# A change to a kernel

A Trainium2 kernel in raw Bass. Each change is traced through the code before it is run; then its result is given, and at the end why.

## The inputs

From the reference program:

~~~python
D_MODEL = 1024
BATCH = 1
SEQ = 2048
DEPTH = 1
N_MIXERS = 4
BLOCK = 128
EPS = 1e-6
SB_HEADS = 16
SB_HEAD_DIM = D_MODEL // SB_HEADS
SB_WIDTH = SB_HEADS * SB_HEAD_DIM
GM_WIDTH = 2 * D_MODEL
GM_CHUNK = 128
GM_GROUPS = 16
CV_WIDTH = 2 * D_MODEL
CV_KERNEL = 31
FX_HEADS = 16
FX_HEAD_DIM = D_MODEL // FX_HEADS
FX_WIDTH = FX_HEADS * FX_HEAD_DIM
kernel_name = "hybrid_sb_gmlp_conv_fox_trunk"
_drawn_inputs = setup_inputs
def setup_inputs(seed: int = 0) -> dict:
    key = jax.random.key(seed)
    ks = iter(jax.random.split(key, 32))
    nA, nB, nC, nD = _layer_counts()
    f32 = jnp.float32
    def nrm(shape, scale):
        return jax.random.normal(next(ks), shape, f32) * scale
    def gain(n, width):
        return 1.0 + nrm((n, width), 0.02)
    d_in = D_MODEL ** -0.5
    return {
        "x": nrm((BATCH, SEQ, D_MODEL), 1.0),
        "a_norm": gain(nA, D_MODEL),
        "a_w_in": nrm((nA, D_MODEL, 4 * SB_WIDTH), d_in),
        "a_w_out": nrm((nA, SB_WIDTH, D_MODEL), SB_WIDTH ** -0.5),
        "b_norm": gain(nB, D_MODEL),
        "b_w_in": nrm((nB, D_MODEL, 3 * GM_WIDTH), d_in),
        "b_v_ln_g": gain(nB, GM_WIDTH),
        "b_v_ln_b": nrm((nB, GM_WIDTH), 0.02),
        "b_w_s": nrm((nB, GM_GROUPS, GM_CHUNK, GM_CHUNK), GM_CHUNK ** -0.5),
        "b_b_s": 1.0 + nrm((nB, GM_GROUPS, GM_CHUNK), 0.1),
        "b_w_out": nrm((nB, GM_WIDTH, D_MODEL), GM_WIDTH ** -0.5),
        "c_norm": gain(nC, D_MODEL),
        "c_w_in": nrm((nC, D_MODEL, 3 * CV_WIDTH), d_in),
        "c_conv_w": nrm((nC, CV_KERNEL, CV_WIDTH), CV_KERNEL ** -0.5),
        "c_conv_b": nrm((nC, CV_WIDTH), 0.02),
        "c_ln_g": gain(nC, CV_WIDTH),
        "c_ln_b": nrm((nC, CV_WIDTH), 0.02),
        "c_w_out": nrm((nC, CV_WIDTH, D_MODEL), CV_WIDTH ** -0.5),
        "d_norm": gain(nD, D_MODEL),
        "d_w_in": nrm((nD, D_MODEL, 4 * FX_WIDTH + FX_HEADS), d_in),
        "d_b_f": 3.0 + nrm((nD, FX_HEADS), 0.5),
        "d_w_out": nrm((nD, FX_WIDTH, D_MODEL), FX_WIDTH ** -0.5),
        "final_norm": 1.0 + nrm((D_MODEL,), 0.02),
    }
def setup_inputs(seed=0):
    import zlib
    import numpy as np
    out = dict(_drawn_inputs(seed))
    spreads = {}
    factors = {'a_norm': 4.658, 'final_norm': 2.825}
    for name, (base, spread) in spreads.items():
        noise = np.random.default_rng([zlib.crc32(name.encode()), seed]).standard_normal(out[name].shape)
        drawn = base * np.exp(spread * noise) if base else spread * noise
        out[name] = __import__('jax').numpy.asarray(drawn.astype(out[name].dtype))
    for name, factor in factors.items():
        out[name] = (out[name] * factor).astype(out[name].dtype)
    return out
~~~

## The kernel

This version passes the check below. Parts that the changes do not touch are left out, as marked.

~~~python
import concourse.bass as bass
from concourse import mybir
from contextlib import ExitStack
F32 = mybir.dt.float32
F32R = mybir.dt.float32r
BF16 = mybir.dt.bfloat16
ALU = mybir.AluOpType
ACT = mybir.ActivationFunctionType
P = 128
S = 2048
D = 1024
H = 16
DH = D // H
KT = D // P
NB = S // P
CH = 512
NC = S // CH
CB = CH // P
# ... lines 19 to 21 left out
HH = H // 2
GB = 2
GT = GB * P
SCRATCH = 1024
KB = 1024
AT_IDENT = SCRATCH + 128
AT_HT_HI = AT_IDENT + 512
AT_HT_LO = AT_HT_HI + 64 * KB
# ... lines 30 to 36 stand in the diff
AT_OST = BASE + 80 * KB
AT_A = BASE + 84 * KB
AT_B = BASE + 86 * KB
AT_MASK = BASE + 88 * KB
AT_VT = BASE + 90 * KB
AT_SMALL = AT_VT + 512
AT_WV = [(BASE, BASE + 16 * KB), (BASE + 32 * KB, BASE + 48 * KB)]
AT_XT = [BASE + 64 * KB, BASE + 68 * KB, BASE + 72 * KB]
# ... lines 45 to 60 left out
def place(nc, name, shape, dt, offset):
    return nc.alloc_sbuf_tensor_at(name, shape, dt, offset=offset)
def as_f32(ap):
    return ap.bitcast(F32)
QPM = 3 * KT
LAST_G = KT - 2
# ... lines 67 to 73 left out
def projection_groups():
# ... lines 75 to 82 left out
    first, last = number["g", LAST_G], number["g", KT - 1]
# ... lines 84 to 87 left out
NG = len(GROUPS)
# ... lines 89 to 95 left out
GATES_STORED = low_stores(NG - 1)
def column_tile_index(tile):
    kind, pair = tile
    return {"q": 0, "k": KT, "g": 2 * KT}[kind] + pair
# ... lines 100 to 109 stand in the diff
LEAD_FILL = 6
FILL_NUM, FILL_DEN = 6688, 2000
def filled(n):
    made = BEFORE * QPM + LEAD_FILL * min(n + 1 + LEAD_SCORES, LEAD_SCORES)
    return min(made + max(n + 1, 0) * FILL_NUM // FILL_DEN, NG * QPM)
def done_step(g):
    n = -LEAD_SCORES - 1
    while filled(n) < (g + 1) * QPM:
        n += 1
    return n
DONE = [done_step(g) for g in range(NG)]
LOAD_W = {DONE[FINAL_G[t - 2]] + 1: t for t in range(2, NT)}
HI_W = {n + 5: t for n, t in LOAD_W.items()}
LO_W = {n + 7: t for n, t in LOAD_W.items()}
GROUPS_DONE = {n: [g for g in range(BEFORE, NG) if DONE[g] == n] for n in range(-LEAD_SCORES, NS + 8)}
LOW_LAG = 4
MADE_LOW = {n: [g for g in range(BEFORE, NG) if DONE[g] + (LOW_LAG if BEFORE + 3 <= g < NG - 2 else 2) == n]
            for n in range(-LEAD_SCORES, NS + 12)}
WO_FROM = [DONE[GROUP_OF["g", KT - 1, c]] + 1 for c in range(2)]
WO_AT = {WO_FROM[k // (KT // 2)] + k % (KT // 2): k for k in range(KT)}
WO_HIGH_AT = {n + 6: k for n, k in WO_AT.items()}
# ... lines 131 to 133 left out
PAIR_DIF = each_head((-14, -11, -7, 0))
PAIR_HI = each_head((-12, -9, -5, 2))
PAIR_LO = each_head((-10, -7, -3, 4))
TG = S // GT
OUTM = GB * 2 * QPM
RG = len(AT_SLOT)
RX = len(AT_XAGAIN)
SHORT_FROM = DONE[GROUP_OF["g", KT - 1, 2]] + 1
LAST_K_FROM = NS - HS + 4 * CB + 3
REST_FROM = DONE[NG - 1] + 1
PIECE = 2
PIECES = KT // PIECE
PIECE_STEP = [SHORT_FROM + 8, SHORT_FROM + 11, SHORT_FROM + 14, LAST_K_FROM + 4] + [REST_FROM + at for at in (6, 7, 8, 10)]
LAST_PIECE_STEP = PIECE_STEP[-1] + 4
SUM_AT = {n: i for i, n in enumerate(PIECE_STEP)}
GATE_AT = {n + 2: i for i, n in enumerate(PIECE_STEP)}
LOW_AT = {n + 4: i for i, n in enumerate(PIECE_STEP)}
OUT_FROM = REST_FROM
OUT_FILL = 6
def out_filled(n):
    return min(max(n + 1 - OUT_FROM, 0) * OUT_FILL, OUTM)
def score_cols(m):
    _, c, j, r = STEPS[m]
    return r * P if j == c else 0
# ... lines 158 to 160 left out
def turn_width(m):
    _, c, j, _ = STEPS[m]
    return (sigma_block(m) + 1) * P if j == c else CH
def chunk_end(m):
    h, c, j, r = STEPS[m]
    return NC * h + c if j == NC - 1 and r == CB - 1 else None
def inside(m):
    return 0 <= m < NS
# ... lines 169 to 181 left out
def all_stages(nc, x, xT, a_norm, w_v, w_qkg, w_out, wo_low_parts, v_dram, qk_hi, qk_lo, g_dram, o_hi, o_lo,
                         final_norm, out):
    with ExitStack() as ctx:
        def sem(name):
            return ctx.enter_context(nc.semaphore(name))
        def sems(name, count):
            return [sem(f"{name}{n}") for n in range(count)]
        ident = place(nc, "ident", [P, P], F32, AT_IDENT)
# ... lines 190 to 203 left out
        zeros = place(nc, "zeros", [H, DH], F32, AT_SMALL + 352)
        none = place(nc, "zeros_first", [H, DH], F32, AT_SMALL + 608)
        v_first = place(nc, "v_first_rows", [NB, D], F32, AT_VFIRST)
        w_hi = [place(nc, f"w_hi{b}", [P, KT, P], F32R, AT_W[b][0]) for b in range(2)]
        w_lo = [place(nc, f"w_lo{b}", [P, KT, P], F32R, AT_W[b][1]) for b in range(2)]
# ... lines 209 to 217 stand in the diff
        rt_lo = [place(nc, f"r_turned_lo{n}", [P, CH], F32R, AT_RT + 4 * KB * n + 2 * KB) for n in range(RT)]
        o_st = [place(nc, f"o_stage{n}", [P, CH], F32, AT_OST + 2 * KB * n) for n in range(RO)]
        unbroken = place(nc, "unbroken", [P, CH], F32, AT_MASK)
        vT = place(nc, "v_first_T", [P, KT, NB], F32, AT_VT)
# ... lines 222 to 224 left out
        stage_raw = [place(nc, f"w_out_raw{n}", [P, D], F32, at[0]) for n, at in enumerate(AT_WSTAGE)]
# ... lines 226 to 229 left out
        gt = [place(nc, f"gate{n}", [P, KT, GT], F32, at[2]) for n, at in enumerate(AT_SLOT)]
        m_hi = [place(nc, f"gated_hi{n}", [P, KT, GT], F32R, at[1]) for n, at in enumerate(AT_SLOT)]
        m_lo = [place(nc, f"gated_lo{n}", [P, KT, GT], F32R, at[2]) for n, at in enumerate(AT_SLOT)]
        xy = [place(nc, f"x_again{n}", [P, D], F32, at) for n, at in enumerate(AT_XAGAIN)]
        norm_row = place(nc, "final_norm_row", [P, D], F32, AT_NORM_ROW)
        junk2 = place(nc, "square_junk2", [P, D], BF16, AT_JUNK2)
        stat2 = place(nc, "stat2", [P, RX, 4], F32, AT_STAT2)
        last_sums = place(nc, "last_block_sums", [P, 4], F32, AT_STAT2 + 128)
# ... lines 238 to 244 stand in the diff
        v_ps = p_ps + [t_ps[2], o_ps]
        y_ps = [p_ps, z_ps, t_ps[:2], [t_ps[2], o_ps]]
        s_ident = sem("ident_ready")
# ... lines 248 to 286 left out
        s_k = sems("k_chunk_loaded", NC)
        s_q = sems("q_chunk_loaded", 2)
        s_const = sem("constants_ready")
        s_z = sem("scores_ready")
# ... lines 291 to 296 stand in the diff
        s_o = sem("o_ready")
        s_ost = sem("o_evacuated")
        s_woraw = sems("w_out_raw_loaded", RW)
# ... lines 300 to 305 left out
        s_oout = sems("o_stored", RO)
# ... lines 307 to 334 left out
        LAST = NB - 1
# ... lines 336 to 344 left out
        def half(f):
            return slice(f * KT // 2, (f + 1) * KT // 2)
        def quarter(q):
            return slice(2 * q, 2 * q + 2)
        def loads_of_xT(n):
# ... lines 350 to 355 stand in the diff
            if h and j == NC - 1:
                eng.wait_ge(s_o, NC * h)
        with nc.Block() as block:
            @block.sync
            def _(sp):
# ... lines 361 to 374 left out
                def load_pair(h, j):
# ... lines 376 to 378 left out
                    blocks = slice(j * CB, (j + 1) * CB)
                    sp.dma_start(va[d % 2][:], v_dram[h, 0:P, blocks, :]).then_inc(s_va[d % 2], 16)
                    sp.dma_start(vb[d % 2][:], v_dram[h, 1:P + 1, blocks, :]).then_inc(s_va[d % 2], 16)
# ... lines 382 to 391 left out
                def store_out_weight(k):
                    rows = slice(k * P, (k + 1) * P)
                    sp.wait_ge(s_wolo, k + 1)
                    sp.dma_start(wo_low_parts[rows, :], as_f32(stage_lo[k % RW][:])).then_inc(s_wost[k % RW], 16)
# ... lines 396 to 398 left out
                def load_k(h, j):
                    sp.wait_ge(s_ghi, high_stores(GROUP_OF["k", h // 2, j]))
                    sp.wait_ge(s_gst, low_stores(GROUP_OF["k", h // 2, j]))
# ... lines 402 to 409 stand in the diff
                    before = (h, c - 2) if c >= 2 else (h - 1, c + 2)
# ... lines 411 to 419 stand in the diff
                    rows, cols = slice(k.start * P, k.stop * P), slice(t * GT, (t + 1) * GT)
                    for tile, src in ((oa, o_hi), (ob, o_lo), (gt, g_dram)):
                        sp.dma_start(tile[t % RG][:, k, :], src[rows, cols].rearrange("(k p) t -> p k t", p=P)).then_inc(loaded, 16)
# ... lines 423 to 436 left out
                sp.dma_start(xt[2][:, half(0), :], xT[2][:, half(0), :]).then_inc(s_xThalf, 16)
                sp.dma_start(xt[2][:, half(1), :], xT[2][:, half(1), :]).then_inc(s_xT[2], 16)
# ... lines 439 to 474 left out
                for n in range(-LEAD_SCORES, NS):
# ... lines 476 to 483 left out
                    h, at = (n + HS // 2) // HS, (n + HS // 2) % HS - HS // 2
# ... lines 485 to 500 left out
                    if n in WO_AT:
# ... lines 502 to 504 left out
                        rows = slice(k * P, (k + 1) * P)
                        sp.dma_start(wo_raw[:, k, :], w_out[rows, :]).then_inc(s_woagain[k], 16)
                        sp.dma_start(as_f32(wo_lo[:, k, :]), wo_low_parts[rows, :]).then_inc(s_wolow, 16)
# ... lines 508 to 515 stand in the diff
                            load_xy(b)
                    if n == LAST_K_FROM:
                        sp.wait_ge(s_gst, low_stores(GROUP_OF["g", KT - 1, 0]))
                        chunk_stored(0)
                        load_group(0, slice(LAST_G, KT), s_first)
                    if n == REST_FROM:
                        sp.wait_ge(s_p, NG)
                        load_group(1, slice(0, KT), s_in[1])
                        sp.dma_start(norm_row[:], final_norm.rearrange("(a n) -> a n", a=1).to_broadcast([P, D])).then_inc(s_nrow, 16)
                    if n == NS - 2:
                        sp.wait_ge(s_z, NS)
# ... lines 527 to 529 left out
                    if n == NS - 1:
                        sp.wait_ge(s_t, NS)
                        load_group(3, slice(0, KT), s_in[3])
                sp.wait_ge(s_o, H * NC)
# ... lines 534 to 546 left out
                sp.dma_start(out[LAST * P:(LAST + 1) * P, CH:D], xy[(LAST + 1) % RX][:, CH:D]).then_inc(s_laststored, 16)
# ... lines 548 to 551 left out
            def _(pool):
# ... lines 553 to 561 left out
                for t in range(NT):
                    pool.wait_ge(s_wraw[t % 2], 16 * (t // 2 + 1))
                    for k in range(KT):
                        last = nc.gpsimd.tensor_scalar(w_raw[t % 2][:, k, :], w_raw[t % 2][:, k, :], norm_col[:, k:k + 1], None, ALU.mult)
                    last.then_inc(s_wnormed, 1)
            @block.tensor
            def _(pe):
# ... lines 569 to 572 left out
                def products(v, ks):
                    f, (c, tok) = v // NB, block_of(v % NB)
                    for k in ks:
                        for n, (a, b) in enumerate(((hT_hi, wv_hi[f]), (hT_hi, wv_lo[f]), (hT_lo, wv_hi[f]))):
                            last = nc.tensor.matmul(v_ps[v % len(v_ps)][:], a[:, c, k, tok], b[:, k, :],
# ... lines 578 to 582 left out
                for q in range(KT // 2):
                    for v in range(2):
# ... lines 585 to 588 left out
                        for k in range(2 * q, 2 * q + 2):
                            if v == 0:
                                pe.wait_ge(s_wvlo, k + 1)
                            last = products(v, [k])
                        if q == KT // 2 - 1:
                            last.then_inc(s_v, 1)
# ... lines 595 to 609 left out
                def project(start, stop):
                    for i in range(start, stop):
                        g, n = i // QPM, i % QPM
                        t, c = GROUPS[g]
                        if n == 0:
                            if g == FIRST_G[t]:
                                pe.wait_ge(s_wlo, t + 1)
                            if t < 2:
                                pe.wait_ge(s_hlo, NB + (c + 1) * CB)
                            if g < RP:
                                pe.wait_ge(s_vst, 2 * NB - RP + g + 1)
                            else:
                                pe.wait_ge(s_plo, g - RP + 1)
                        k, (a, b) = n // 3, ((w_hi, hT_hi), (w_hi, hT_lo), (w_lo, hT_hi))[n % 3]
                        last = nc.tensor.matmul(p_ps[g % RP][:], a[t % 2][:, k, :], b[:, c, k, :],
                                                start=(n == 0), stop=(n == QPM - 1))
                        if n == QPM - 1:
# ... lines 627 to 653 stand in the diff
                    w = turn_width(m)
                    if c == 0 and r == 0:
                        pe.wait_ge(s_dlo, NC * h + j + 1)
                    begin, end = j == c and r == 0, j == NC - 1 and r == CB - 1
                    if begin and NC * h + c:
                        pe.wait_ge(s_ost, NC * h + c)
                    pe.wait_ge(s_lo, m + 1)
# ... lines 661 to 667 stand in the diff
                def put_out(start, stop):
                    for i in range(start, stop):
                        t, half, m = i // OUTM, i // QPM, i % QPM
                        n, f, k = half // 2, half % 2, m // 3
# ... lines 672 to 685 left out
                        if m == 0 and n == 2:
                            pe.wait_ge(s_u, NS)
                        if m == 0 and n == len(y_ps):
                            pe.wait_ge(s_ost, H * NC)
# ... lines 690 to 692 left out
                        tok = slice(n % GB * P, (n % GB + 1) * P)
                        last = nc.tensor.matmul(y_banks(n)[f][:], a[t % RG][:, k, tok], b[:, k, f * CH:(f + 1) * CH],
                                                start=(m == 0), stop=(m == QPM - 1))
                        if m == QPM - 1:
                            last.then_inc(s_y, 1)
                project(0, filled(-LEAD_SCORES - 1))
                pe.wait_ge(s_vfirst, 16)
# ... lines 700 to 716 stand in the diff
                    for k in range(KT):
                        for n, (a, b) in enumerate(((m_hi, wo_hi), (m_hi, wo_lo), (m_lo, wo_hi))):
                            last = nc.tensor.matmul(bank[:, 0:cols.stop - cols.start],
                                                    a[(TG - 1) % RG][:, k, (GB - 1) * P:GB * P], b[:, k, cols],
                                                    start=(k == 0 and n == 0), stop=(k == KT - 1 and n == 2))
                    last.then_inc(s_y, 1)
            @block.scalar
            def _(act):
# ... lines 725 to 732 left out
                def h_hi(n):
# ... lines 734 to 739 left out
                    nc.scalar.activation(hT_hi[:, c, :, tok], xt[n % 3][:], ACT.Copy).then_inc(s_hhi, 1)
                def first_hi(b, q):
                    c, tok = block_of(b)
                    act.wait_ge(s_xTq[b][q], 16)
                    nc.scalar.activation(hT_hi[:, c, quarter(q), tok], xt[b][:, quarter(q), :],
                                         ACT.Copy).then_inc(s_hhi if q == KT // 2 - 1 else s_qhi, 1)
# ... lines 746 to 753 left out
                def empty_v(v):
# ... lines 755 to 762 left out
                    rows = vst[v % 2][:].rearrange("p (h n) -> p h n", h=HH)
# ... lines 764 to 766 left out
                def dv_hi(h, j):
                    d = NC * h + j
                    act.wait_ge(s_dif, d + 1)
                    dv_free(act, h, j)
                    nc.scalar.activation(dv_head[:, j * CB:(j + 1) * CB, 0:DH], va[d % 2][:], ACT.Copy).then_inc(s_dhi, 1)
                def weight_hi(t):
                    act.wait_ge(s_wnormed, t + 1)
                    nc.scalar.activation(w_hi[t % 2][:], w_raw[t % 2][:], ACT.Copy).then_inc(s_whi, 1)
                def made_high(g):
                    kind = TILES[GROUPS[g][0]][0]
                    act.wait_ge(s_p, g + 1)
                    if g:
                        act.wait_ge(s_plo, g)
                        act.wait_ge(s_ghi, high_stores(g - 1))
                    if kind == "g":
                        nc.scalar.activation(as_f32(made_hi[:]), p_ps[g % RP][:], ACT.Sigmoid).then_inc(s_phi, 1)
                    else:
                        nc.scalar.activation(made_hi[:], p_ps[g % RP][:], ACT.Copy).then_inc(s_phi, 1)
# ... lines 785 to 789 left out
                def store_high(g):
                    kind, rows, cols = made_place(g)
                    if kind != "g":
                        act.wait_ge(s_phi, g + 1)
                        act.dma_start(qk_hi[rows, cols], as_f32(made_hi[:])).then_inc(s_ghi, 16)
                def store_low(g):
                    kind, rows, cols = made_place(g)
                    act.wait_ge(s_plo, g + 1)
                    act.dma_start((g_dram if kind == "g" else qk_lo)[rows, cols], as_f32(made_lo[:])).then_inc(s_gst, 16)
                def out_weight_hi(k):
                    act.wait_ge(s_woraw[k % RW], 16 * (k // RW + 1))
                    nc.scalar.activation(stage_hi[k % RW][:], stage_raw[k % RW][:], ACT.Copy).then_inc(s_wohi, 1)
                def out_weight_high(k):
                    act.wait_ge(s_woagain[k], 16)
                    nc.scalar.activation(wo_hi[:, k, :], wo_raw[:, k, :], ACT.Copy).then_inc(s_woparts, 1)
                def stick(m):
                    w = CH - score_cols(m)
                    act.wait_ge(s_z, m + 1)
# ... lines 808 to 816 stand in the diff
                        act.wait_ge(s_oout[e % RO], 32 * (e // RO))
                    nc.scalar.activation(o_st[e % RO][:], o_ps[:], ACT.Copy).then_inc(s_ost, 1)
                def store_o(e):
                    h, c = e // NC, e % NC
                    rows, cols = slice(h * DH, (h + 1) * DH), slice(c * CH, (c + 1) * CH)
                    act.wait_ge(s_ost, e + 1)
                    act.dma_start(o_hi[rows, cols], o_st[e % RO][0:DH, :]).then_inc(s_oout[e % RO], 16)
                    act.dma_start(o_lo[rows, cols], o_st[e % RO][DH:P, :]).then_inc(s_oout[e % RO], 16)
                def piece_start(i):
                    t, k = i // PIECES, piece_ks(i)
                    act.wait_ge(s_psum, i + 1)
                    for j in range(k.start, k.stop):
                        for b in range(GB):
                            part = oa[t][:, j, b * P:(b + 1) * P]
                            first = t * GB + b
                            last = nc.scalar.activation(part, part, ACT.Identity, bias=vT[:, j, first:first + 1])
                    last.then_inc(s_pstart, 1)
                def piece_high(i):
                    t, k = i // PIECES, piece_ks(i)
                    act.wait_ge(s_pgated, i + 1)
                    nc.scalar.activation(m_hi[t][:, k, :], oa[t][:, k, :], ACT.Copy).then_inc(s_phigh, 1)
                def gated_high(t):
                    act.wait_ge(s_gated, t - 1)
                    nc.scalar.activation(m_hi[t % RG][:], oa[t % RG][:], ACT.Copy).then_inc(s_mhi, 1)
# ... lines 841 to 893 left out
                dv_hi(0, 0)
                dv_hi(0, 1)
                for g in range(2, BEFORE):
                    made_high(g)
                    store_high(g)
                    store_low(g)
                act.wait_ge(s_vturned, 1)
# ... lines 901 to 932 stand in the diff
                    for b in range(GB):
                        finish(GB * (t - 1) + b)
                for n in range(GB * (TG - 1), NB - 1):
# ... lines 936 to 938 left out
            def _(dve):
# ... lines 940 to 952 left out
                def h_lo(n):
                    c, tok = block_of(n % NB)
                    dve.wait_ge(s_hhi, n + 1)
                    nc.vector.tensor_tensor(hT_lo[:, c, :, tok], xt[n % 3][:], as_f32(hT_hi[:, c, :, tok]),
                                            ALU.subtract).then_inc(s_hlo, 1)
                def first_lo(b, q):
                    c, tok = block_of(b)
                    last = q == KT // 2 - 1
                    dve.wait_ge(s_hhi if last else s_qhi, b + 1 if last else 2 * q + b + 1)
                    nc.vector.tensor_tensor(hT_lo[:, c, quarter(q), tok], xt[b][:, quarter(q), :],
                                            as_f32(hT_hi[:, c, quarter(q), tok]), ALU.subtract).then_inc(s_hlo if last else s_qlo, 1)
# ... lines 964 to 972 left out
                def dif(h, j):
                    d = NC * h + j
                    dve.wait_ge(s_va[d % 2], 32 * (d // 2 + 1))
                    nc.vector.tensor_tensor(va[d % 2][:], vb[d % 2][:], va[d % 2][:], ALU.subtract).then_inc(s_dif, 1)
                def dv_low(h, j):
                    d = NC * h + j
                    dve.wait_ge(s_dhi, d + 1)
                    blocks = slice(j * CB, (j + 1) * CB)
                    nc.vector.tensor_tensor(dv_head[:, blocks, DH:P], va[d % 2][:], as_f32(dv_head[:, blocks, 0:DH]),
                                            ALU.subtract).then_inc(s_dlo, 1)
                def out_weight_lo(k):
                    dve.wait_ge(s_wohi, k + 1)
                    nc.vector.tensor_tensor(stage_lo[k % RW][:], stage_raw[k % RW][:], as_f32(stage_hi[k % RW][:]),
                                            ALU.subtract).then_inc(s_wolo, 1)
                def weight_lo(t):
                    dve.wait_ge(s_whi, t + 1)
                    nc.vector.tensor_tensor(w_lo[t % 2][:], w_raw[t % 2][:], as_f32(w_hi[t % 2][:]), ALU.subtract).then_inc(s_wlo, 1)
                def made_low(g):
                    kind = TILES[GROUPS[g][0]][0]
                    dve.wait_ge(s_phi, g + 1)
                    if g:
                        dve.wait_ge(s_gst, low_stores(g - 1))
                    if kind == "g":
                        nc.vector.tensor_tensor(as_f32(made_lo[:]), p_ps[g % RP][:], as_f32(made_hi[:]), ALU.mult).then_inc(s_plo, 1)
                    else:
                        nc.vector.tensor_tensor(made_lo[:], p_ps[g % RP][:], as_f32(made_hi[:]), ALU.subtract).then_inc(s_plo, 1)
                def scan(m):
                    _, c, j, r = STEPS[m]
                    u = u_t[(m // CB) % RU][r][:, 0:CH - score_cols(m)]
                    start, other, op = 1.0, unbroken[:, 0:CH - score_cols(m)], ALU.max
                    if j != c:
                        other, op = u, ALU.min
                        w = CH - score_cols(m - CB)
                        start = u_t[(m // CB - 1) % RU][r][:, w - 1:w]
                        dve.wait_ge(s_r, m - CB + 1)
# ... lines 1008 to 1017 stand in the diff
                    if i == PIECES - 1:
                        dve.wait_ge(s_first, 48)
                    nc.vector.tensor_tensor(oa[t][:, k, :], oa[t][:, k, :], ob[t][:, k, :], ALU.add).then_inc(s_psum, 1)
                def piece_gate(i):
                    t, k = i // PIECES, piece_ks(i)
                    dve.wait_ge(s_pstart, i + 1)
                    nc.vector.tensor_tensor(oa[t][:, k, :], oa[t][:, k, :], gt[t][:, k, :], ALU.mult).then_inc(s_pgated, 1)
                def piece_low(i):
                    t, k = i // PIECES, piece_ks(i)
                    dve.wait_ge(s_phigh, i + 1)
                    nc.vector.tensor_tensor(m_lo[t][:, k, :], oa[t][:, k, :], as_f32(m_hi[t][:, k, :]), ALU.subtract).then_inc(s_plow, 1)
                def group_start(t):
# ... lines 1030 to 1032 left out
                    blocks = oa[t % RG][:].rearrange("p k (b t) -> p k b t", t=P)
                    start_v = vT[:, :, t * GB:(t + 1) * GB].unsqueeze(3).to_broadcast([P, KT, GB, P])
                    nc.vector.tensor_tensor(blocks, blocks, start_v, ALU.add).then_inc(s_start, 1)
# ... lines 1036 to 1038 left out
                def gated_low(t):
                    dve.wait_ge(s_mhi, t - 1)
                    nc.vector.tensor_tensor(m_lo[t % RG][:], oa[t % RG][:], as_f32(m_hi[t % RG][:]), ALU.subtract).then_inc(s_mlo, 1)
                def residual(n, f):
                    if f == 0:
                        dve.wait_ge(s_xy[n % RX], 16 * (n // RX + 1))
                    dve.wait_ge(s_y, 2 * n + f + 1)
                    cols = slice(f * CH, (f + 1) * CH)
                    nc.vector.tensor_tensor(xy[n % RX][:, cols], y_banks(n)[f][:], xy[n % RX][:, cols], ALU.add).then_inc(s_res, 1)
# ... lines 1048 to 1054 left out
                def last_block():
                    here, scaled_y = xy[LAST % RX], xy[(LAST + 1) % RX]
# ... lines 1057 to 1080 left out
                    for f in range(2):
                        cols = slice(f * CH, (f + 1) * CH)
                        nc.vector.tensor_scalar(scaled_y[:, cols], scaled_y[:, cols], st[:, 3:4], st[:, 0:1], ALU.mult, ALU.mult).then_inc(s_out, 1)
# ... lines 1084 to 1109 left out
                made_low(0)
                made_low(1)
                dif(0, 0)
                dif(0, 1)
                dv_low(0, 0)
                dv_low(0, 1)
# ... lines 1116 to 1143 stand in the diff
                        group_start(t + 1)
                        gated(t + 1)
                    for n in range(GB * (t - 1), GB * t):
                        if n:
                            residual(n, 0)
                            residual(n, 1)
# ... lines 1150 to 1157 left out
def stick_breaking_layer(nc, x, xT, a_norm, w_v, w_qkg, w_out, final_norm, out):
# ... lines 1159 to 1161 left out
    qk_hi = scratch("qk_hi_cols", [2 * D, S], F32)
    qk_lo = scratch("qk_lo_cols", [2 * D, S], F32)
# ... lines 1164 to 1191 left out
~~~

## The check

Each version is built for the chip and then run in the instruction-level simulator with its race detector on. The run must end, and the outputs must be finite and agree with the reference within bounds. A version can fail by a data race, a semaphore race, a deadlock, NaN or inf, wrong values, a read of memory that it has not written, or a refusal by the build. The simulator fills memory that was never written with NaN and refuses most reads of bytes that still belong to an earlier tile. The race detector takes semaphore waits and drains, with what follows from them, as order. Queue order serves between TensorE's matmuls and transposes, except in the row-tile case below; on another engine it does not order a compute instruction's write after an earlier compute instruction's read, whatever the distance. It also counts as data races, when nothing orders them, two engines on one PSUM bank and 32-partition quadrant, reads included; two matmuls from different row tiles of one tiling mode into one bank and quadrant; and two Pool instructions in which different Q7 cores both read or both write the same 16 partitions, the cores being counted from each operand's start partition. A wait on an engine's compute instruction covers its earlier compute instructions. Most reads of SBUF or PSUM bytes last written under another tensor's name are refused, padding included.

## Change 1, to the kernel above

~~~diff
--- before.py
+++ after.py
@@ -30,7 +30,7 @@
 BASE = AT_HT_LO + 64 * KB
 AT_W = [(BASE + 8 * KB * b, BASE + 8 * KB * b + 4 * KB) for b in range(2)]
 AT_Y = BASE + 16 * KB
-AT_X = BASE + 24 * KB
+AT_Q = [BASE + 82 * KB, BASE + 92 * KB]
 AT_U = BASE + 32 * KB
 AT_RT = BASE + 56 * KB
 AT_DV = BASE + 68 * KB
@@ -100,10 +100,12 @@
 STEPS = [(h, c, j, r) for h in range(H) for c in range(NC) for j in range(c, NC) for r in range(CB)]
 HS = len(STEPS) // H
 NS = len(STEPS)
-LEAD_SCORES = 9
+PAIR = 2
+LEAD_SCORES = 10
 LEAD_TURN = 2
-LEAD_SCAN = 6
-RU, RZ, RT, RO, RP = 3, 2, 3, 2, 2
+LEAD_SCAN = 8
+RU, RZ, RT, RO, RP = 3, 2, 3, 1, 2
+HALF = P // 2
 TURN_AFTER = 4
 WARM = 9
 BEFORE = 5
@@ -209,9 +211,10 @@
         w_raw = [place(nc, f"w_raw{b}", [P, KT, P], F32, AT_W[b][1]) for b in range(2)]
         made_hi = place(nc, "made_hi", [P, CH], F32R, AT_A)
         made_lo = place(nc, "made_lo", [P, CH], F32R, AT_B)
-        k_parts = place(nc, "k_parts", [P, S], F32R, AT_Y)
-        q_parts = [place(nc, f"q_parts{n}", [P, CH], F32R, AT_X + 4 * KB * n) for n in range(2)]
-        q_swapped = [place(nc, f"q_swapped{n}", [P, CH], F32R, AT_X + 4 * KB * n + 2 * KB) for n in range(2)]
+        k_hi = place(nc, "k_hi_twice", [P, S], F32R, AT_Y)
+        k_lo = place(nc, "k_lo_twice", [P, S], F32R, AT_Y + 8 * KB)
+        q_hi = [place(nc, f"q_hi{n}", [P, CH // 2], F32R, at) for n, at in enumerate(AT_Q)]
+        q_lo = [place(nc, f"q_lo{n}", [P, CH // 2], F32R, at + KB) for n, at in enumerate(AT_Q)]
         dv_head = place(nc, "dv_head", [P, NB, P], F32R, AT_DV)
         u_t = [[place(nc, f"u{n}_{r}", [P, CH], F32, AT_U + 2 * KB * (CB * n + r)) for r in range(CB)] for n in range(RU)]
         rt_hi = [place(nc, f"r_turned_hi{n}", [P, CH], F32R, AT_RT + 4 * KB * n) for n in range(RT)]
@@ -238,7 +241,8 @@
         def pb(name):
             return ctx.enter_context(nc.psum_tensor(name, [P, CH], F32))
         z_ps = [pb(f"z_ps{n}") for n in range(RZ)]
-        t_ps = [pb(f"turn_ps{n}") for n in range(RT)]
+        turn_ps = ctx.enter_context(nc.psum_tensor("turn_ps", [P, 2, CH], F32))
+        t_ps = [turn_ps[:, 0, :], turn_ps[:, 1, :], pb("spare_ps")]
         o_ps = pb("o_ps")
         p_ps = [pb(f"proj_ps{n}") for n in range(RP)]
         row_ps = z_ps + t_ps[:2]
@@ -291,6 +295,7 @@
         s_u = sem("u_ready")
         s_r = sem("scan_ready")
         s_t = sem("turned")
+        s_w = sem("first_of_pair_weighed")
         s_hi = sem("r_hi_ready")
         s_lo = sem("r_lo_ready")
         s_dvused = sem("dv_chunk_used")
@@ -350,6 +355,12 @@
             return n // 3 + (1 if n % 3 == 2 else 0)
         def v_stored(eng, v):
             eng.wait_ge(s_vout[v % 2], sum(32 if n % NB else 16 for n in range(v % 2, v + 1, 2)))
+        def turned(m):
+            blocks = turn_width(m) // P
+            at = m % PAIR * PAIR * P
+            return turn_ps[:, :, at:at + blocks * HALF].rearrange("p half (t n) -> p half t n", n=HALF)
+        def by_halves(tile, m):
+            return tile[:, 0:turn_width(m)].rearrange("p (t half n) -> p half t n", half=2, n=HALF)
         def dv_free(eng, h, j):
             if h and j < NC - 1:
                 eng.wait_ge(s_dvused, (NC - 1) * (h - 1) + j + 1)
@@ -402,8 +413,9 @@
                     if h:
                         sp.wait_ge(s_z, STEPS.index((h - 1, j, j, CB - 1)) + 1)
                     rows, cols = slice(D + h * DH, D + (h + 1) * DH), slice(j * CH, (j + 1) * CH)
-                    sp.dma_start(as_f32(k_parts[0:DH, cols]), qk_hi[rows, cols]).then_inc(s_k[j], 16)
-                    sp.dma_start(as_f32(k_parts[DH:P, cols]), qk_lo[rows, cols]).then_inc(s_k[j], 16)
+                    for tile, src in ((k_hi, qk_hi), (k_lo, qk_lo)):
+                        sp.dma_start(as_f32(tile[0:HALF, cols]), src[rows, cols]).then_inc(s_k[j], 16)
+                        sp.dma_start(as_f32(tile[HALF:P, cols]), src[rows, cols]).then_inc(s_k[j], 16)
                 def load_q(h, c):
                     sp.wait_ge(s_ghi, high_stores(GROUP_OF["q", h // 2, c]))
                     sp.wait_ge(s_gst, low_stores(GROUP_OF["q", h // 2, c]))
@@ -411,9 +423,11 @@
                     if before[0] >= 0:
                         sp.wait_ge(s_z, STEPS.index((*before, NC - 1, CB - 1)) + 1)
                     rows, cols = slice(h * DH, (h + 1) * DH), slice(c * CH, (c + 1) * CH)
-                    for tile, top, bottom in ((q_parts, qk_hi, qk_lo), (q_swapped, qk_lo, qk_hi)):
-                        sp.dma_start(as_f32(tile[c % 2][0:DH, :]), top[rows, cols]).then_inc(s_q[c % 2], 16)
-                        sp.dma_start(as_f32(tile[c % 2][DH:P, :]), bottom[rows, cols]).then_inc(s_q[c % 2], 16)
+                    for tile, src in ((q_hi, qk_hi), (q_lo, qk_lo)):
+                        blocks = src[rows, cols].rearrange("p (i two t) -> p two i t", two=PAIR, t=P)
+                        for odd in range(PAIR):
+                            here = as_f32(tile[c % 2][odd * HALF:(odd + 1) * HALF, :]).rearrange("p (i t) -> p i t", t=P)
+                            sp.dma_start(here, blocks[:, odd]).then_inc(s_q[c % 2], 16)
                 def chunk_stored(c):
                     sp.wait_ge(s_oout[c % RO], 32 * ((NC * (H - 1) + c) // RO + 1))
                 def load_group(t, k, loaded):
@@ -508,8 +522,7 @@
                     if n == SHORT_FROM:
                         sp.wait_ge(s_p, GROUP_OF["g", KT - 1, 2] + 1)
                         sp.wait_ge(s_gst, low_stores(GROUP_OF["g", LAST_G - 1, NC - 1]))
-                        for par in range(2):
-                            sp.wait_ge(s_oout[par], 32 * 2 * LAST_G * NC // 2)
+                        sp.wait_ge(s_oout[0], 32 * 2 * LAST_G * NC)
                         load_group(0, slice(0, LAST_G), s_in[0])
                     if n == SHORT_FROM + 2:
                         for b in range(2):
@@ -627,27 +640,36 @@
                             last.then_inc(s_p, 1)
                 def scores(m):
                     h, c, j, r = STEPS[m]
-                    lo = score_cols(m)
                     if c == 0 and r == 0:
-                        pe.wait_ge(s_k[j], 32 * (h + 1))
+                        pe.wait_ge(s_k[j], 64 * (h + 1))
                     if j == c and r == 0:
                         pe.wait_ge(s_q[c % 2], 64 * (2 * h + c // 2 + 1))
                     if m >= RZ:
-                        pe.wait_ge(s_u, m - RZ + 1)
-                    tau = slice(r * P, (r + 1) * P)
-                    sig = slice(j * CH + lo, (j + 1) * CH)
-                    out = z_ps[m % RZ][:, 0:CH - lo]
-                    nc.tensor.matmul(out, q_parts[c % 2][:, tau], k_parts[:, sig], start=True, stop=False)
-                    nc.tensor.matmul(out, q_swapped[c % 2][:, tau], k_parts[:, sig], start=False, stop=True).then_inc(s_z, 1)
+                        pe.wait_ge(s_u, m - RZ + PAIR)
+                    tau = slice(r // PAIR * P, (r // PAIR + 1) * P)
+                    for n, (a, b) in enumerate(((q_hi, k_hi), (q_lo, k_hi), (q_hi, k_lo))):
+                        for odd in range(PAIR):
+                            rows = slice(odd * HALF, (odd + 1) * HALF)
+                            lo = score_cols(m + odd)
+                            sig = slice(j * CH + lo, (j + 1) * CH)
+                            last = nc.tensor.matmul(z_ps[(m + odd) % RZ][:, 0:CH - lo], a[c % 2][rows, tau], b[rows, sig],
+                                                    start=(n == 0), stop=(n == 2))
+                            if n == 2:
+                                last.then_inc(s_z, 1)
                 def turn(m):
                     _, c, j, _ = STEPS[m]
                     r = sigma_block(m)
                     unit = (m // CB) % RU
                     pe.wait_ge(s_r, m - m % CB + CB)
+                    if m and m % PAIR == 0:
+                        pe.wait_ge(s_lo, m)
                     for t in range(turn_width(m) // P):
                         lo = t * P if j == c else 0
-                        last = nc.tensor.transpose(t_ps[m % RT][:, t * P:(t + 1) * P],
-                                                   u_t[unit][t][:, r * P - lo:(r + 1) * P - lo], ident[:])
+                        for half in range(2):
+                            rows = slice(half * HALF, (half + 1) * HALF)
+                            at = m % PAIR * PAIR * P + t * HALF
+                            last = nc.tensor.transpose(turn_ps[:, half, at:at + HALF],
+                                                       u_t[unit][t][rows, r * P - lo:(r + 1) * P - lo], ident[rows, rows])
                     last.then_inc(s_t, 1)
                 def weigh(m):
                     h, c, j, r = STEPS[m]
@@ -661,7 +683,9 @@
                     weights = dv_head[:, j * CB + sigma_block(m), :]
                     nc.tensor.matmul(o_ps[:, 0:w], weights, rt_hi[m % RT][:, 0:w], start=begin, stop=False)
                     last = nc.tensor.matmul(o_ps[:, 0:w], weights, rt_lo[m % RT][:, 0:w], start=False, stop=end)
-                    if end:
+                    if m % PAIR == 0:
+                        last.then_inc(s_w, 1)
+                    elif end:
                         last.then_inc(s_o, 1)
                     elif j == c and r == CB - 1:
                         last.then_inc(s_dvused, 1)
@@ -700,17 +724,20 @@
                 for k in range(KT):
                     last = nc.tensor.transpose(t_ps[2][:, k * NB:(k + 1) * NB], v_first[:, k * P:(k + 1) * P], ident[0:NB, 0:NB])
                 last.then_inc(s_vturned, 1)
-                for n in range(-LEAD_SCORES, NS):
+                for n in range(-LEAD_SCORES, NS, PAIR):
                     if inside(n + LEAD_SCORES):
                         scores(n + LEAD_SCORES)
                     if inside(n + LEAD_TURN):
-                        if n + LEAD_TURN == RT - 1:
+                        if n + LEAD_TURN == 0:
                             pe.wait_ge(s_vT, 1)
                         turn(n + LEAD_TURN)
-                    project(filled(n - 1), filled(n))
-                    put_out(out_filled(n - 1), out_filled(n))
+                        turn(n + LEAD_TURN + 1)
                     if inside(n):
                         weigh(n)
+                    project(filled(n - 1), filled(n + 1))
+                    put_out(out_filled(n - 1), out_filled(n + 1))
+                    if inside(n):
+                        weigh(n + 1)
                 put_out(out_filled(NS - 1), TG * OUTM - QPM)
                 pe.wait_ge(s_res, 2 * (LAST - 3) + 2)
                 for cols, bank in zip(LAST_PARTS[1:], last_banks[1:]):
@@ -808,9 +835,10 @@
                     nc.scalar.activation(u_t[(m // CB) % RU][STEPS[m][3]][:, 0:w], z_ps[m % RZ][:, 0:w],
                                          ACT.Sigmoid, scale=-Z_SCALE).then_inc(s_u, 1)
                 def hi(m):
-                    w = turn_width(m)
-                    act.wait_ge(s_t, m + 1)
-                    nc.scalar.activation(rt_hi[m % RT][:, 0:w], t_ps[m % RT][:, 0:w], ACT.Copy).then_inc(s_hi, 1)
+                    act.wait_ge(s_t, m - m % PAIR + PAIR)
+                    if m % PAIR and m >= RT:
+                        act.wait_ge(s_w, (m - RT) // PAIR + 1)
+                    nc.scalar.activation(by_halves(rt_hi[m % RT][:], m), turned(m), ACT.Copy).then_inc(s_hi, 1)
                 def empty(e):
                     act.wait_ge(s_o, e + 1)
                     if e >= RO:
@@ -901,32 +929,35 @@
                 nc.scalar.activation(vT[:].rearrange("p k b -> p (k b)"), t_ps[2][:, 0:KT * NB], ACT.Copy).then_inc(s_vT, 1)
                 for v in range(2 * NB - 2, 2 * NB):
                     v_stored(act, v)
-                for n in range(-LEAD_SCORES, LAST_PIECE_STEP + 1):
-                    ended = chunk_end(n - 1) if inside(n - 1) else None
+                for n in range(-LEAD_SCORES, LAST_PIECE_STEP + 1, PAIR):
+                    for m in range(n, n + PAIR):
+                        if inside(m + LEAD_SCORES):
+                            stick(m + LEAD_SCORES)
+                    for m in range(n, n + PAIR):
+                        if inside(m + LEAD_TURN):
+                            hi(m + LEAD_TURN)
+                    ended = chunk_end(n + 1) if inside(n + 1) else None
                     if ended is not None:
                         empty(ended)
-                    if inside(n + LEAD_SCORES):
-                        stick(n + LEAD_SCORES)
-                    if ended is not None:
                         store_o(ended)
-                    if inside(n + LEAD_TURN):
-                        hi(n + LEAD_TURN)
-                    for g in GROUPS_DONE.get(n - 1, []):
-                        store_high(g)
-                    for g in MADE_LOW.get(n - 1, []):
-                        store_low(g)
-                    for g in GROUPS_DONE.get(n, []):
-                        made_high(g)
-                    if n in HI_W:
-                        weight_hi(HI_W[n])
-                    if n in PAIR_HI:
-                        dv_hi(*PAIR_HI[n])
-                    if n in SUM_AT:
-                        piece_start(SUM_AT[n])
-                    if n in GATE_AT:
-                        piece_high(GATE_AT[n])
-                    if n in WO_HIGH_AT:
-                        out_weight_high(WO_HIGH_AT[n])
+                    for m in range(n, n + PAIR):
+                        for g in GROUPS_DONE.get(m - PAIR, []):
+                            store_high(g)
+                        for g in MADE_LOW.get(m - PAIR, []):
+                            store_low(g)
+                    for m in range(n, n + PAIR):
+                        for g in GROUPS_DONE.get(m, []):
+                            made_high(g)
+                        if m in HI_W:
+                            weight_hi(HI_W[m])
+                        if m in PAIR_HI:
+                            dv_hi(*PAIR_HI[m])
+                        if m in SUM_AT:
+                            piece_start(SUM_AT[m])
+                        if m in GATE_AT:
+                            piece_high(GATE_AT[m])
+                        if m in WO_HIGH_AT:
+                            out_weight_high(WO_HIGH_AT[m])
                 for t in range(1, TG):
                     if t + 1 < TG:
                         gated_high(t + 1)
@@ -1008,10 +1039,9 @@
                     dve.wait_ge(s_u, m + 1)
                     nc.vector.tensor_tensor_scan(u, u, other, start, ALU.mult, op).then_inc(s_r, 1)
                 def lo(m):
-                    w = turn_width(m)
-                    dve.wait_ge(s_hi, m + 1)
-                    nc.vector.tensor_tensor(rt_lo[m % RT][:, 0:w], t_ps[m % RT][:, 0:w],
-                                            as_f32(rt_hi[m % RT][:, 0:w]), ALU.subtract).then_inc(s_lo, 1)
+                    dve.wait_ge(s_hi, m - m % PAIR + PAIR)
+                    nc.vector.tensor_tensor(by_halves(rt_lo[m % RT][:], m), turned(m),
+                                            by_halves(as_f32(rt_hi[m % RT][:]), m), ALU.subtract).then_inc(s_lo, 1)
                 def piece_sum(i):
                     t, k = i // PIECES, piece_ks(i)
                     dve.wait_ge(s_in[t], 48)
@@ -1116,28 +1146,32 @@
                 for g in range(2, BEFORE):
                     made_low(g)
                 dve.wait_ge(s_const, 2)
-                for n in range(-LEAD_SCORES, LAST_PIECE_STEP + 1):
-                    for g in MADE_LOW.get(n, []):
-                        made_low(g)
-                    if inside(n + LEAD_SCAN):
-                        scan(n + LEAD_SCAN)
-                    if inside(n):
-                        lo(n)
-                    if n in LO_W:
-                        weight_lo(LO_W[n])
-                    if n in PAIR_DIF:
-                        dif(*PAIR_DIF[n])
-                    if n in PAIR_LO:
-                        dv_low(*PAIR_LO[n])
-                    if n in SUM_AT:
-                        piece_sum(SUM_AT[n])
-                    if n in GATE_AT:
-                        piece_gate(GATE_AT[n])
-                    if n in LOW_AT:
-                        piece_low(LOW_AT[n])
-                    for f in range(2):
-                        if n == OUT_FROM + (f + 1) * QPM // OUT_FILL + 1:
-                            residual(0, f)
+                for n in range(-LEAD_SCORES, LAST_PIECE_STEP + 1, PAIR):
+                    for m in range(n, n + PAIR):
+                        for g in MADE_LOW.get(m, []):
+                            made_low(g)
+                    for m in range(n, n + PAIR):
+                        if inside(m + LEAD_SCAN):
+                            scan(m + LEAD_SCAN)
+                    for m in range(n, n + PAIR):
+                        if inside(m + LEAD_TURN):
+                            lo(m + LEAD_TURN)
+                    for m in range(n, n + PAIR):
+                        if m in LO_W:
+                            weight_lo(LO_W[m])
+                        if m in PAIR_DIF:
+                            dif(*PAIR_DIF[m])
+                        if m in PAIR_LO:
+                            dv_low(*PAIR_LO[m])
+                        if m in SUM_AT:
+                            piece_sum(SUM_AT[m])
+                        if m in GATE_AT:
+                            piece_gate(GATE_AT[m])
+                        if m in LOW_AT:
+                            piece_low(LOW_AT[m])
+                        for f in range(2):
+                            if m == OUT_FROM + (f + 1) * QPM // OUT_FILL + 1:
+                                residual(0, f)
                 dve.wait_ge(s_nrow, 16)
                 for t in range(1, TG):
                     if t + 1 < TG:
~~~

### Trace

1. The hunks in order.
   - Addresses: AT_X goes and AT_Q comes, at BASE+82 KB and BASE+92 KB.
   - Constants: PAIR=2, LEAD_SCORES 10, LEAD_SCAN 8, RO 1, HALF 64.
   - Tiles: k_hi/k_lo (8 KB each at AT_Y), q_hi/q_lo (1 KB each).
   - PSUM: turn_ps [P,2,CH], with t_ps[0:2] as views and t_ps[2] as "spare_ps".
   - Semaphore s_w; helpers turned and by_halves.
   - SP: load_k (4 DMAs), load_q (4 DMAs), the s_oout wait.
   - PE: scores by pairs on two row tiles, turn by halves, weigh's s_w, a loop of stride 2.
   - ACT: hi waits on s_t and s_w; paired loop. DVE: lo waits on s_hi; paired loop.

2. SBUF. `o_st` is now one tile, 80 to 82 KB past BASE. q_hi[0] and q_lo[0] fill 82 to 84, and AT_A starts at 84. k_hi fills 16 to 24 and k_lo 24 to 32, where the old q tiles were; AT_U starts at 32. The second q pair is 92 to 94 KB. BASE = 1024+128+512+131072 = 132736, so the top is 132736+96256 = 228992, below 224 KiB = 229376. The printed AT_SMALL tiles end near 91.4 KB. The lines that place va, vb, vst and the statistics are left out, so an overlap there cannot be tested.

3. PSUM count: z 2, turn 2, spare 1, o 1, p 2 = 8 banks, as before. turn_ps is exactly two banks, one per half. t_ps[0] is an access pattern, and `t_ps[...][:]` slices it again without harm.

4. Scores: can two row tiles meet in one bank? odd=0 uses rows 0-63 into z_ps[m % 2], odd=1 rows 64-127 into z_ps[(m+1) % 2]. PE calls scores(n+10) with n even, so m is even and each row tile keeps its bank for the whole run. Start flags: n=0 starts each bank once, n=2 stops it. m=0: s_k ≥ 64 from four DMAs and s_q ≥ 64 from four; both counts fit. m=2 waits s_u ≥ 2, m=638 waits s_u ≥ 638, so both banks are empty before the pair writes. Both row tiles raise s_z; the Trainium skill on TensorE says MATMULs complete in program order even when tiled, so m+1 belongs to odd=0.

5. Score values. load_q views columns as `(i two t)`: row half odd holds blocks r=odd and odd+2 at i=0,1, and tau uses r//2. k is written to both halves. The sum is hi·hi + lo·hi + hi·lo; only lo·lo is lost, far below the bounds. All 128 rows of each tile are written before reading.

6. Turn: is each half in its own bank? `turn_ps[:, half, at:at + HALF]` puts rows 0-63 in the first bank and 64-127 in the second; even m takes columns 0-255, odd m 256-511 (4 blocks × 64 = 256). Identity `ident[rows, rows]` starts on the same partition as the data. by_halves maps column t·128+half·64+n, matching the transposed order.

7. Turn bank ordering, since a pair now shares banks. hi(0) waits s_t ≥ 2, hi(1) the same: PE has left. lo(0) waits s_hi ≥ 2, so ACT has left before DVE reads. turn(2) waits s_lo ≥ 2; turn(638) waits s_lo ≥ 638. turn(3) needs none, as it follows turn(2) on PE. turn(0) waits s_vT, and the row users of these banks are earlier in the chain to s_vT. No two engines share the banks.

8. rt slots, RT=3. hi(2) writes slot 2, fresh. hi(3) writes slot 0 and waits s_w ≥ (3-3)//2+1 = 1, raised by weigh(0). hi(4) writes slot 1, last read by weigh(1), which PE issues before turn(4); s_t ≥ 6 covers it. hi(639) waits s_w ≥ 319: weigh(636) is the 319th even step. lo follows hi by s_hi. Does s_w steal an increment? Chunk ends and dvused need r=3, always odd m, so the elif loses nothing.

9. u slots, RU=3: does stick(12) overwrite bytes still read? It replaces u of unit 0. Turns 0-3 precede scores(12) on PE (n=2), so s_z ≥ 13 covers them. The scan of unit 1 reads unit 0's last columns: scan(4) must be done. Earlier turns up to turn(3) wait only s_r ≥ 4, which does not cover it. The new s_lo wait does: turn(2) waits s_lo ≥ 2, and lo(1), in DVE iteration -2, comes after scan(6) and scan(7). A wait on lo(1) covers these. For m=n+10, turn(n) waits lo(n-1), behind scan(n+5); m+1 needs scan(n+3). Covered throughout.

10. Deadlock around hi(3): PE at n=0 does scores(10), turn(2), turn(3), weigh(0). weigh(0) needs lo(0), which needs hi(0) and hi(1) only. ACT then passes hi(3). At a chunk end n+1, ACT's empty waits weigh(n+1); PE's next begin waits s_ost, with scores and turns before it already served. No cycle.

11. Projection and pieces. filled(n-1) to filled(n+1) is contiguous; filled(-11)=120. LEAD 10 gives 180 before step 0; DONE[95] = 635, so REST_FROM=636 and the last piece step is 650. put_out makes 24 products in the loop, needing pieces 0-3, low by step 627. ACT's made_high falls in the PE iteration of DONE, made_low at least one pair later. Pieces 642, 643, 644, 646: sums, gates and lows stay ordered two steps apart.

12. RO=1. empty(e) waits s_oout[0] ≥ 32·e, so one store pair is in flight per semaphore. `32 * 2 * LAST_G * NC` = 1536 = 48 chunks, heads 0-11. chunk_stored(0) = 32·61. These agree.

13. Builder: the turned operands have four dimensions and cross two banks in one read; the Trainium skill on advanced details says several PSUM banks may be read by one instruction. Engines and dtypes are legal.

14. Weighing: no fault is found. The riskiest new access is ACT's overwrite of rt_hi at odd m while PE may read it, closed by `act.wait_ge(s_w, (m - RT) // PAIR + 1)`; next is the reuse of u, closed by `pe.wait_ge(s_lo, m)`. What remains open is hidden aliasing of the q addresses. A pass is forecast.

Verdict before the run: it passes the check (chance of passing: 69 in 100).

### Result

The version passed the check.

## Why change 1 passed

A near version failed with a data race:

~~~text
PsumBankConflict: PSUM bank conflict (core 0): Activation READ(turn_ps) and the earlier PE WRITE(turn_ps) both use PSUM bank 2, partitions 0-31, and nothing orders them: the earlier instruction is PE instruction #1012 and engine Activation is only synchronized with PE instructions through #1007.
Prior Instruction I-2882 :  PE Matmult out=[dt.float32@turn_ps_set+384:[[1024, 128], [1, 64]]] in=[dt.float32@ident_49_set:[[128, 64], [1, 64]], dt.float32@u0_2_93_set:[[512, 64], [1, 128]]] start_tensor_calc=True stop_tensor_calc=True is_transpose=True tile_size=(64, 128) tile_position=(0, 0) 
[cut]
~~~

From that version to this one:

~~~diff
--- before.py
+++ after.py
@@ -662,6 +662,6 @@
                     unit = (m // CB) % RU
                     pe.wait_ge(s_r, m - m % CB + CB)
-                    if m >= PAIR:
-                        pe.wait_ge(s_lo, m - PAIR + 1)
+                    if m and m % PAIR == 0:
+                        pe.wait_ge(s_lo, m)
                     for t in range(turn_width(m) // P):
                         lo = t * P if j == c else 0
@@ -836,5 +836,5 @@
                                          ACT.Sigmoid, scale=-Z_SCALE).then_inc(s_u, 1)
                 def hi(m):
-                    act.wait_ge(s_t, m + 1)
+                    act.wait_ge(s_t, m - m % PAIR + PAIR)
                     if m % PAIR and m >= RT:
                         act.wait_ge(s_w, (m - RT) // PAIR + 1)
@@ -1040,5 +1040,5 @@
                     nc.vector.tensor_tensor_scan(u, u, other, start, ALU.mult, op).then_inc(s_r, 1)
                 def lo(m):
-                    dve.wait_ge(s_hi, m + 1)
+                    dve.wait_ge(s_hi, m - m % PAIR + PAIR)
                     nc.vector.tensor_tensor(by_halves(rt_lo[m % RT][:], m), turned(m),
                                             by_halves(as_f32(rt_hi[m % RT][:]), m), ALU.subtract).then_inc(s_lo, 1)
~~~

The easiest place to break is `turn_ps`. An even step m and its odd partner use different columns, but both cover the same two banks and all four quadrants. The rule, from the PSUM skill page and the check, is that two engines on one bank and quadrant conflict even at disjoint columns.

The near version's `hi(m)` waited only `act.wait_ge(s_t, m + 1)`. For even m that covers its own turn, not the partner's. The message shows this: Activation is ordered through PE #1007, while #1012 writes `turn_ps` at offset 384 from `u0_2`. By `at = m % PAIR * PAIR * P + t * HALF`, 384 is 256 + 2·64: an odd turn, t=2, half 0, the fifth transpose of that turn. The reader is likely the even partner's `hi`; the message does not print its step.

`act.wait_ge(s_t, m - m % PAIR + PAIR)` makes both reads follow both turns. The other two edits close the same exposure elsewhere. `dve.wait_ge(s_hi, m - m % PAIR + PAIR)` keeps `lo` of the even step off the banks while `hi` of the odd one reads. `pe.wait_ge(s_lo, m)` holds the next even turn until both `lo` have finished, where `m - PAIR + 1` covered only the first. Those two alone were not run.

On a chip. No chip run of this version is shown, and a pass in the simulator leaves that open.

The trace in hindsight. Step 7 decided it: hi(0) and hi(1) wait s_t ≥ 2, lo(0) waits s_hi ≥ 2, turn(2) waits s_lo ≥ 2. That is the hazard which failed in the near version. Recounted and agreeing: 228992 bytes, eight banks, hi(639) waiting s_w ≥ 319, scan(n+3) needed against scan(n+5) covered, DONE[95] = 635, 1536 for 48 chunks.

Step 2 left aliasing of the q addresses with unprinted tiles open; the pass settles it for this checker. Step 7's remark on the row users' chain rested on left-out lines. Step 14 ranked the `rt_hi` reuse as riskiest; its closing line holds, but the near run broke at the shared turn banks.

To carry over. When two pipeline steps are packed into the same PSUM banks at different columns, check that every engine's wait covers the whole pair: all writes before the first read, each reading engine finished before the next, and all reads before the next pair's first write.
